# A change to a kernel

A Trainium2 kernel in Tile. Each change is traced through the code before it is run; then its result is given, and at the end why.

## The inputs

From the reference program:

~~~python
D_MODEL = 4096
BATCH = 1
SEQ = 256
DEPTH = 1
MIX_W = D_MODEL
HEAD_DIM = 128
ATTN_W = MIX_W // 2
CONV_W = MIX_W - ATTN_W
N_ATTN_HEADS = ATTN_W // HEAD_DIM
N_CONV_GROUPS = CONV_W // HEAD_DIM
BLOCK = 256
TOPK = 3
QCHUNK = 32
CONV_WIDTH = 3
NUM_BUCKETS = 32
MAX_DISTANCE = 128
EPS = 1e-6
PROJ_W = 4 * ATTN_W + 4 * CONV_W
kernel_name = "hymba_moba_shortconv_t5bias"
_drawn_inputs = setup_inputs
def setup_inputs(seed: int = 0) -> dict:
    key = jax.random.key(seed)
    ks = jax.random.split(key, 8)
    x = jax.random.normal(ks[0], (BATCH, SEQ, D_MODEL), jnp.float32)
    norm_gain = 1.0 + 0.02 * jax.random.normal(ks[1], (DEPTH, D_MODEL), jnp.float32)
    w_in = jax.random.normal(ks[2], (DEPTH, D_MODEL, PROJ_W), jnp.float32) * D_MODEL ** -0.5
    conv_w = jax.random.normal(ks[3], (DEPTH, CONV_WIDTH, CONV_W), jnp.float32) * CONV_WIDTH ** -0.5
    w_out = jax.random.normal(ks[4], (DEPTH, ATTN_W + CONV_W, D_MODEL), jnp.float32) * (ATTN_W + CONV_W) ** -0.5
    rel_bias = 0.5 * jax.random.normal(ks[5], (NUM_BUCKETS, N_ATTN_HEADS), jnp.float32)
    final_gain = 1.0 + 0.02 * jax.random.normal(ks[6], (D_MODEL,), jnp.float32)
    return {"x": x, "norm_gain": norm_gain, "w_in": w_in, "conv_w": conv_w,
            "w_out": w_out, "rel_bias": rel_bias, "final_gain": final_gain}
def setup_inputs(seed=0):
    import zlib
    import numpy as np
    out = dict(_drawn_inputs(seed))
    spreads = {}
    factors = {'norm_gain': 3.477, 'final_gain': 7.926, 'rel_bias': 5.913}
    for name, (base, spread) in spreads.items():
        noise = np.random.default_rng([zlib.crc32(name.encode()), seed]).standard_normal(out[name].shape)
        drawn = base * np.exp(spread * noise) if base else spread * noise
        out[name] = jnp.asarray(drawn.astype(out[name].dtype))
    for name, factor in factors.items():
        out[name] = (out[name] * factor).astype(out[name].dtype)
    return out
~~~

## The kernel

This version passes the check below.

~~~python
from contextlib import ExitStack
import numpy as np
import concourse.bass as bass
import concourse.tile as tile
from concourse import mybir
from concourse._compat import with_exitstack
from concourse.masks import make_identity
F32 = mybir.dt.float32
F32R = mybir.dt.float32r
BF16 = mybir.dt.bfloat16
AF = mybir.ActivationFunctionType
ALU = mybir.AluOpType
AX = mybir.AxisListType
P = 128
S = 256
D = 4096
KT = D // P
NQ = KT // 2
H = 16
HG = 4
NDP = 4
EPS = 1e-6
SCALE = 128 ** -0.5
MASKED = -1e30
B = 512
QUAD = 4 * B
WARM = 12
AHEAD = 2
RING = 3
SLOT = 4
LO = 4
HI = 2
LEAD = 2
KEPT = 13
BUCKETS = 32
COPIES = 32
EDGES = [16, 19, 21, 24, 27, 31, 35, 40, 46, 52, 59, 67, 77, 87, 99, 113]
SEVEN = frozenset((0, 2, 4, 6, 8, 10, 12))
FIRST = (1, 3, 5, 7, 0, 9, 2, 11, 4, 8, 6, 10, 13, 12, 14, 15)
USUAL = (0, 1, 2, 3, 4, 5, 6, 7, 8, 9, 10, 11, 12, 13, 14, 15)
N_PAIRS = 16
PAIRS = [x for g in range(4) for x in (((0, 1), g), ((2, 3), g))]
PAIRS += [x for g in range(4) for x in (((4, 6), g), ((7, 5), g))]
ORDERS = [FIRST] + [USUAL] * (N_PAIRS - 1) + [FIRST] + [USUAL] * (NDP - 1)
SEVENS = [SEVEN] * (N_PAIRS + NDP)
SEVENS[0] = SEVENS[N_PAIRS] = SEVEN - {0, 2, 4, 6}
SEVENS[1] = SEVEN - {0, 2}
RAISE = {(1, 1): 4, (1, 3): 6, (1, 12): 0, (1, 14): 2,
         (N_PAIRS, 6): 0, (N_PAIRS, 8): 2, (N_PAIRS, 10): 4, (N_PAIRS, 12): 6}
M_AT = {(15, 3): 1, (15, 5): 3, (15, 7): 5, (15, 8): 7, (15, 9): 0, (15, 10): 9, (15, 11): 2,
        (15, 13): 11, (15, 14): 4, (15, 15): 8, (16, 0): 6, (16, 2): 10, (16, 3): 13, (16, 5): 12,
        (16, 7): 14, (16, 9): 15}
@with_exitstack
def hymba_layer(ctx: ExitStack, tc: tile.TileContext, xT, xres, gain, w, convw, wout,
                relb, onehot, fgain, out):
    nc = tc.nc
    PSUM = bass.MemoryType.PSUM
    ps_ = ctx.enter_context(tc.tile_pool(name="ps", bufs=1, space=PSUM))
    dram = ctx.enter_context(tc.tile_pool(name="dram", bufs=1, space=bass.MemoryType.DRAM))
    const = ctx.enter_context(tc.tile_pool(name="const", bufs=1, side="left"))
    g_sb = const.tile([P, KT], F32, name="g_sb")
    ident = const.tile([P, P], F32, name="ident")
    make_identity(nc, ident)
    rT = const.tile([P, 2], F32, name="rT")
    rQ = const.tile([P, 2], F32, name="rQ")
    cw = const.tile([P, 16, 3], F32, name="cw")
    sx = const.tile([P, 2, NDP], F32, name="sx")
    ss = const.tile([P, 2, 2 * NDP], F32, name="ss")
    const.tile([P, 8], F32, name="pad")
    bias_d = dram.tile([H, COPIES, 384], F32, name="bias_d")
    m_d = dram.tile([NQ, P, 4 * P], F32, name="m_d")
    kt = ctx.enter_context(tc.tile_pool(name="kt", bufs=1, side="left"))
    wp = ctx.enter_context(tc.tile_pool(name="wp", bufs=1, side="left"))
    ep = ctx.enter_context(tc.tile_pool(name="ep", bufs=1, side="left"))
    right = ExitStack()
    pool = right.enter_context(tc.tile_pool(name="attn", bufs=1, side="right"))
    cur = {"pool": pool}
    def bank(n):
        return ps_.tile([P, 512], F32, name=f"p{n}")
    zero = pool.tile([P, 512], BF16, name="zero", tag="qk", bufs=2)
    nc.vector.memset(zero, 0.0)
    warm = bank(1)
    for _ in range(WARM):
        nc.tensor.matmul(warm, zero[:, :P], zero, start=True, stop=True)
    spare = const.tile([P, 2], F32, name="spare")
    nc.scalar.copy(spare, zero[:, :2])
    A = {}
    def operands(q):
        A[q] = kt.tile([P, 7 if q in SEVEN else 4, 2, P], F32R, name=f"k{q}")
        return A[q]
    def sums_of(c):
        for dst, a, b, op in ((4, 0, 2, ALU.subtract), (5, 4, 1, ALU.subtract),
                              (6, 3, 5, ALU.add), (0, 1, 0, ALU.subtract)):
            nc.vector.tensor_tensor(c[:, dst], c[:, a], c[:, b], op)
    def parts(dst, c):
        nc.scalar.copy(dst[:, :, 0], c)
        nc.vector.tensor_tensor(dst[:, :, 1], c, dst[:, :, 0].bitcast(F32), ALU.subtract)
    def x_load(q):
        xr = pool.tile([P, 2, S], F32, name="xr", tag="pt", bufs=4)
        nc.sync.dma_start(xr, xT[q].rearrange("p (k t) -> p k t", k=2))
        return xr
    def x_scaled(q, xr):
        c = ep.tile([P, 8, P], F32, name="c", bufs=2)
        for j in range(2):
            nc.scalar.activation(c[:, 2 * j:2 * j + 2], xr[:, j].rearrange("p (a b) -> p a b", a=2),
                                 AF.Copy, scale=g_sb[:, 2 * q + j:2 * q + j + 1])
        return c
    def x_parts(q, xr):
        dst = operands(q)
        if q in SEVENS[0]:
            c = x_scaled(q, xr)
            sums_of(c)
            parts(dst, c[:, :7])
            return
        for j in range(2):
            d, xk = dst[:, 2 * j:2 * j + 2], xr[:, j].rearrange("p (a b) -> p a b", a=2)
            g = g_sb[:, 2 * q + j:2 * q + j + 1]
            nc.scalar.activation(d[:, :, 0], xk, AF.Copy, scale=g)
            nc.vector.scalar_tensor_tensor(d[:, :, 1], xk, g, d[:, :, 0].bitcast(F32),
                                           op0=ALU.mult, op1=ALU.subtract)
    def m_load(q):
        c = ep.tile([P, 8, P], F32, name="c", bufs=2)
        nc.sync.dma_start(c[:, :4], m_d[q].rearrange("p (a b) -> p a b", a=4))
        return c
    def m_parts(q, c):
        dst = operands(q)
        if q in SEVENS[N_PAIRS]:
            sums_of(c)
            parts(dst, c[:, :7])
        else:
            parts(dst[:, :4], c[:, :4])
    def made_up(q, c):
        sums_of(c)
        parts(A[q][:, 4:7], c[:, 4:7])
        parts(A[q][:, :1], c[:, :1])
    def squares(n):
        p, t = divmod(n, 2)
        xq = pool.tile([P, 2, B], F32, name="xq", tag="qk"[t]).rearrange("p n c -> p (n c)")
        nc.sync.dma_start(xq, xres[p][:, t * 2 * B:(t + 1) * 2 * B])
        nc.scalar.activation(xq, xq, AF.Square, accum_out=sx[:, t, p:p + 1])
    def rsqrt(dst, ps, n):
        v = const.tile([P, n], F32, name="rs_v", tag=f"rs_v{n}")
        s = const.tile([P, n], F32, name="rs_s", tag=f"rs_s{n}")
        nc.vector.tensor_scalar(v, ps, 1.0 / D, EPS, op0=ALU.mult, op1=ALU.add)
        nc.scalar.activation(s, v, AF.Sqrt)
        nc.vector.reciprocal(dst, s)
        nc.vector.tensor_tensor(s, dst, dst, ALU.mult)
        nc.vector.tensor_tensor(s, s, v, ALU.mult)
        nc.vector.tensor_scalar(s, s, -0.5, 1.5, op0=ALU.mult, op1=ALU.add)
        nc.vector.tensor_tensor(dst, dst, s, ALU.mult)
    def token_scale():
        s2 = const.tile([P, 2], F32, name="s2x")
        nc.vector.tensor_reduce(s2, sx, axis=AX.X, op=ALU.add)
        rsqrt(rT, s2, 2)
        nc.vector.tensor_scalar(rQ, rT, SCALE, None, op0=ALU.mult)
    def r_(t):
        return rT[:, t:t + 1]
    def bias_rows():
        tab = pool.tile([BUCKETS + 1, H], F32, name="tab", tag="lg", bufs=2)
        nc.vector.memset(tab, MASKED)
        nc.sync.dma_start(tab[:BUCKETS], relb)
        oh = pool.tile([BUCKETS + 1, 384], F32, name="oh", tag="bt", bufs=2)
        nc.sync.dma_start(oh, onehot)
        ps = bank(5)
        nc.tensor.matmul(ps[:H, :384], tab, oh, start=True, stop=True)
        row = pool.tile([H, 384], F32, name="row", tag="lg", bufs=2)
        nc.vector.tensor_copy(row, ps[:H, :384])
        return row
    def bias_store(row):
        nc.sync.dma_start(bias_d, row[:, None, :].to_broadcast([H, COPIES, 384]))
    V, Z, Q, K, QK, SM, PT, AM, BT, MT = [{} for _ in range(10)]
    def bias_load(h):
        if h >= H:
            return
        bt = BT[h] = pool.tile([P, 384], F32, name="bt", bufs=2)
        base = bias_d.offset + h * COPIES * 384
        for a in range(0, P, COPIES):
            for c0, c1, at in ((0, S, P - 1), (S, 384, S - 1)):
                nc.sync.dma_start(bt[a:a + COPIES, c0:c1],
                                  bass.AP(tensor=bias_d.tensor, offset=base + at - a,
                                          ap=[[383, COPIES], [1, c1 - c0]]))
    def turn(h, n):
        g, c = h // HG, (h % HG) * P
        ps = bank(n)
        for i, src in enumerate((Q, K)):
            for t in range(2):
                nc.tensor.transpose(ps[:, i * S + t * P:i * S + (t + 1) * P], src[g][:, t, c:c + P], ident)
        QK[h] = pool.tile([P, 512], F32, name="qk", bufs=2)
        nc.scalar.copy(QK[h], ps)
    def scores(h, n):
        qk, bt = QK.pop(h), BT.pop(h)
        ps = bank(n)
        nc.tensor.matmul(ps[:, :S], qk[:, P:S], qk[:, S:], start=True, stop=True)
        nc.tensor.matmul(ps[:, S:384], qk[:, :P], qk[:, S:384], start=True, stop=True)
        lg = pool.tile([P, 384], F32, name="lg", bufs=2)
        nc.vector.tensor_tensor(lg, ps[:, :384], bt, ALU.add)
        bias_load(h + 2)
        st = pool.tile([P, 6], F32, name="st", bufs=5)
        for i, (a, b) in enumerate(((0, S), (S, 384))):
            nc.vector.tensor_reduce(st[:, i:i + 1], lg[:, a:b], axis=AX.X, op=ALU.max, negate=True)
            nc.scalar.activation(lg[:, a:b], lg[:, a:b], AF.Exp, bias=st[:, i:i + 1],
                                 accum_out=st[:, 2 + i:3 + i])
        nc.vector.reciprocal(st[:, 4:6], st[:, 2:4])
        SM[h] = lg, st
    def probs(h, n):
        ps = bank(n)
        lg, st = SM[h]
        for j in range(3):
            nc.tensor.transpose(ps[:, j * P:(j + 1) * P], lg[:, j * P:(j + 1) * P], ident)
        PT[h] = pool.tile([P, 2 * S], F32, name="pt", bufs=4)[:, :384]
        nc.scalar.copy(PT[h], ps[:, :384])
    def values(h, n):
        g, c = h // HG, (h % HG) * P
        v, pt = V[g][:, :, c:c + P], PT.pop(h)
        st = SM.pop(h)[1]
        ps = bank(n)
        nc.tensor.matmul(ps[:, :P], pt[:, S:], v[:, 0], start=True, stop=True)
        nc.tensor.matmul(ps[:, P:S], pt[:, :P], v[:, 0], start=True, stop=False)
        nc.tensor.matmul(ps[:, P:S], pt[:, P:S], v[:, 1], start=False, stop=True)
        AM[h] = pool.tile([P, 2, P], F32, name="am", bufs=2)
        for t in range(2):
            nc.vector.scalar_tensor_tensor(AM[h][:, t], ps[:, t * P:(t + 1) * P], st[:, 5 - t:6 - t],
                                           Z[g][:, t, c:c + P], op0=ALU.mult, op1=ALU.mult)
    def m_tile(k):
        if k % 2 == 0:
            if k < H:
                t = ep.tile([P, 8, P], F32, name="c", bufs=2)[:, :4].rearrange("p (k a) c -> p k (a c)", k=2)
            else:
                t = cur["pool"].tile([P, 2, S], F32, name="mt", bufs=2)
            MT[k // 2] = t
        return MT[k // 2][:, k % 2]
    def m_store(k):
        if k % 2:
            nc.sync.dma_start(m_d[k // 2], MT.pop(k // 2).rearrange("p k t -> p (k t)"))
    def mixed(h, n):
        am = AM.pop(h)
        ps = bank(n)
        for t in range(2):
            nc.tensor.transpose(ps[:, t * P:(t + 1) * P], am[:, t], ident)
        nc.scalar.copy(m_tile(h), ps[:, :S])
        m_store(h)
    cv = {}
    right2 = ExitStack()
    def open_conv():
        right.close()
        cur["pool"] = right2.enter_context(tc.tile_pool(name="conv", bufs=1, side="right"))
        nc.sync.dma_start(cw, convw)
    def conv(k, n):
        j = (k % 4) * P
        s, b = cv["s"][:, :, j:j + P], cv["b"][:, :, j:j + P]
        ps = bank(n)
        for t in range(2):
            nc.tensor.transpose(ps[:, t * P:(t + 1) * P], s[:, t], ident)
        for t in range(2):
            nc.tensor.transpose(ps[:, S + t * P:S + (t + 1) * P], b[:, t], ident)
        y = cur["pool"].tile([P, S], F32, name="y", bufs=2)
        nc.scalar.activation(y, ps[:, :S], AF.Copy, scale=cw[:, k, 2:3])
        for i in (1, 2):
            nc.vector.scalar_tensor_tensor(y[:, i:], ps[:, :S - i], cw[:, k, 2 - i:3 - i], y[:, i:],
                                           op0=ALU.mult, op1=ALU.add)
        nc.vector.tensor_tensor(m_tile(16 + k), ps[:, S:], y, ALU.mult)
        m_store(16 + k)
    ENDS = ((3, 1, 1, "v"), (2, 1, 0, "e"), (4, 0, 0, "u"), (8, 0, 1, "w"))
    def early(acc):
        e, v, u, w_ = (ep.tile([P, B], F32, name=f"e{i}") for i in range(4))
        nc.scalar.copy(e, acc[1])
        nc.vector.tensor_tensor(v, acc[6], e, ALU.add)
        nc.vector.tensor_tensor(u, acc[7], v, ALU.add)
        nc.vector.tensor_tensor(v, acc[5], v, ALU.subtract)
        nc.vector.tensor_tensor(w_, acc[5], u, ALU.subtract)
        return {"e": e, "v": v, "u": u, "w": w_}
    def scaled(es, rows):
        for _, t, n, name in ENDS:
            nc.scalar.activation(es[name], es[name], AF.Copy, scale=rows[n][:, t:t + 1])
    def scaled(e, r):
        nc.scalar.activation(e, e, AF.Copy, scale=r)
    def two_done(dsts, rows):
        acc, es = cur["acc"], cur["es"]
        for b_, t, n, name in ENDS:
            nc.vector.scalar_tensor_tensor(dsts[n][:, t], acc[b_], rows[n][:, t:t + 1], es[name],
                                           op0=ALU.mult, op1=ALU.add)
    def qk_end(g):
        Q[g], K[g] = (pool.tile([P, 2, B], F32, name=x) for x in "qk")
        two_done((Q[g], K[g]), (rQ, rT))
    def vz_end(g):
        V[g], Z[g] = (pool.tile([P, 2, B], F32, name=x, tag=y) for x, y in ("vq", "zk"))
        two_done((V[g], Z[g]), (rT, rT))
        nc.scalar.activation(Z[g], Z[g], AF.Silu)
    def hc_end(g):
        if g == 0:
            open_conv()
        h, s = cur["pool"].tile([P, 2, B], F32, name="ch", tag="hz"), cur["pool"].tile([P, 2, B], F32, name="s")
        cv["s"] = s
        two_done((h, s), (rT, rT))
        nc.vector.tensor_tensor(s, s, h, ALU.mult)
    def zb_end(g):
        z, b = cur["pool"].tile([P, 2, B], F32, name="cz", tag="hz"), cur["pool"].tile([P, 2, B], F32, name="b")
        cv["b"] = b
        two_done((z, b), (rT, rT))
        nc.scalar.activation(z, z, AF.Silu)
        nc.vector.tensor_tensor(b, b, z, ALU.mult)
    fin = {}
    def open_out():
        right2.close()
        fin["pool"] = ctx.enter_context(tc.tile_pool(name="fin", bufs=1, side="right"))
        fin["hg"] = fin["pool"].tile([P, 2, D], F32, name="hg")
        out_load(0)
    def out_load(p):
        nc.sync.dma_start(fin["hg"][:, :, 2 * p * B:2 * (p + 1) * B], xres[p].rearrange("p (t f) -> p t f", t=2))
    def gain_load(p):
        gf = fin["gf"] = ep.tile([P, 8, P], F32, name="c", bufs=2).rearrange("p n c -> p (n c)")
        nc.sync.dma_start(gf, bass.AP(tensor=fgain.tensor, offset=fgain.offset + p * 2 * B,
                                      ap=[[0, P], [1, 2 * B]]))
    def row_of(p, t, n):
        c = 2 * p + n
        return fin["hg"][:, t, c * B:(c + 1) * B]
    def out_early(p, acc):
        v, u = (ep.tile([P, B], F32, name=f"e{i}") for i in range(2))
        x11, x12, x21, x22 = row_of(p, 1, 0), row_of(p, 1, 1), row_of(p, 0, 0), row_of(p, 0, 1)
        nc.scalar.copy(v, acc[1])
        nc.vector.tensor_tensor(x11, x11, v, ALU.add)
        nc.vector.tensor_tensor(v, acc[6], v, ALU.add)
        nc.vector.tensor_tensor(u, acc[7], v, ALU.add)
        nc.vector.tensor_tensor(v, acc[5], v, ALU.subtract)
        nc.vector.tensor_tensor(x12, x12, v, ALU.add)
        nc.vector.tensor_tensor(x21, x21, u, ALU.add)
        nc.vector.tensor_tensor(u, acc[5], u, ALU.subtract)
        nc.vector.tensor_tensor(x22, x22, u, ALU.add)
        gain_load(p)
    def out_end(p, ts=(1, 0), accs=(2, 3, 4, 8)):
        for b_, t, n, _ in ENDS:
            if t not in ts or b_ not in accs:
                continue
            hh = row_of(p, t, n)
            nc.vector.tensor_tensor(hh, cur["acc"][b_], hh, ALU.add)
            sq = ep.tile([P, B], F32, name=f"e{2 + n}")
            nc.scalar.activation(sq, hh, AF.Square, accum_out=ss[:, t, 2 * p + n:2 * p + n + 1])
            nc.vector.tensor_tensor(hh, hh, fin["gf"][:, n * B:(n + 1) * B], ALU.mult)
    def finish(t):
        s2 = const.tile([P, 1], F32, name="s2", bufs=2)
        nc.vector.tensor_reduce(s2, ss[:, t], axis=AX.X, op=ALU.add)
        rf = const.tile([P, 1], F32, name="rf", bufs=2)
        rsqrt(rf, s2, 1)
        for n, (a, b) in enumerate(((0, 512), (512, 1024), (1024, 2048), (2048, 3072), (3072, 4096))):
            row = fin["hg"][:, t, a:b]
            if n == 2:
                nc.scalar.activation(row, row, AF.Copy, scale=rf)
            else:
                nc.vector.tensor_scalar(row, row, rf, None, op0=ALU.mult)
            nc.sync.dma_start(out[t * P:(t + 1) * P, a:b], row)
    quads = [(p, i, q) for p, order in enumerate(ORDERS) for i, q in enumerate(order)]
    raws, xrs, halves, sums, kept_at = {}, {}, {}, {}, []
    def load(n):
        if n >= len(quads):
            return
        p, i, q = quads[n]
        raw = raws[n] = wp.tile([P, QUAD], F32, name="raw", bufs=AHEAD + 1)
        src = w[n] if n < w.shape[0] else wout[n - w.shape[0]]
        if p == 0:
            if i == 0:
                nc.scalar.dma_start(g_sb, gain)
                xr = xrs[q] = pool.tile([P, 2, S], F32, name="xr", tag="pt", bufs=4)
                for j, engine in enumerate((nc.sync, nc.scalar)):
                    engine.dma_start(xr[:, j], xT[q][:, j * S:(j + 1) * S])
            else:
                xrs[q] = x_load(q)
        if n < LEAD:
            for j in range(4):
                nc.sync.dma_start(raw[:, j * B:(j + 1) * B], src[:, j * B:(j + 1) * B])
        else:
            nc.sync.dma_start(raw, src)
    def units_of(n):
        p, i, q = quads[n]
        if q in SEVENS[p]:
            return [(n, "raw", 1, (((1, 1),), ((6, 3),), ((3, 2),))),
                    (n, "sum", 0, (((4, 5),), ((0, 7),))),
                    (n, "sum", 2, (((5, 6),), ((2, 4),)))]
        a, b = (((1, 3), (0, 8)), ((1, 2), (0, 4))), (((3, 3), (2, 8)), ((3, 2), (2, 4)))
        if n < LEAD or p == N_PAIRS + NDP - 1 and i >= KEPT:
            return [(n, "raw", 0, a), (n, "raw", 2, b)]
        return [(n, "raw", 0, a + b)]
    units = [u for n in range(len(quads)) for u in units_of(n)]
    def split(u):
        n, kind, at, products = units[u]
        first = u == 0 or units[u - 1][0] != n
        p, i, q = quads[n]
        if first:
            load(n + AHEAD)
            if p == 0:
                x_parts(q, xrs.pop(q))
            if q in SEVENS[p]:
                raw = raws[n].rearrange("p (b c) -> p b c", b=4)
                t = sums[n] = wp.tile([P, 4, B], F32, name="sum")
                nc.vector.tensor_tensor(t[:, :2], raw[:, 1:3], raw[:, :1].to_broadcast([P, 2, B]), ALU.add)
                nc.vector.tensor_tensor(t[:, 2], t[:, 0], raw[:, 2], ALU.add)
                nc.vector.tensor_tensor(t[:, 3], t[:, 2], raw[:, 3], ALU.add)
        src = raws[n] if kind == "raw" else sums[n].rearrange("p b c -> p (b c)")
        m = len(products) * B
        src = src[:, at * B:at * B + m]
        if p == N_PAIRS + NDP - 1 and i >= KEPT:
            spot = USUAL[2 * len(kept_at):]
            kept_at.append(u)
            hi, lo = (kt.tile([P, 7 if k in SEVEN else 4, 2, P], F32R, name=f"k{k}")
                      .rearrange("p n h c -> p (n h c)") for k in spot[:2])
        else:
            hi = wp.tile([P, SLOT * B], F32R, name="hi", bufs=RING)
            lo = wp.tile([P, SLOT * B], F32R, name="lo", bufs=RING)
        step = B if n < LEAD else min(m, LO * B)
        for a in range(0, m, step):
            half = step if step < 2 * HI * B else HI * B
            for b in range(a, a + step, half):
                nc.scalar.copy(hi[:, b:b + half], src[:, b:b + half])
            c = slice(a, a + step)
            nc.vector.tensor_tensor(lo[:, c], src[:, c], hi[:, c].bitcast(F32), ALU.subtract)
        halves[u] = hi, lo
    def tasks_of(p):
        t = {}
        def put(at, f, *a):
            t.setdefault(at, []).append((f, a))
        if p < 8 and p % 2:
            for j, (at, banks) in enumerate(zip(((4, 7, 14), (6, 10, 17), (9, 13, 20), (12, 16, 23)),
                                                ((1, 7, 5), (6, 1, 6), (5, 7, 7), (6, 1, 5)))):
                for f, a_, n in zip((turn, scores, probs), at, banks):
                    put(a_, f, p // 2 * HG + j, n)
        elif 2 <= p <= 8:
            for j, (at, banks) in enumerate(zip(((4, 8), (8, 12), (12, 16), (16, 20)),
                                                ((1, 7), (6, 5), (1, 7), (6, 5)))):
                for f, a_, n in zip((values, mixed), at, banks):
                    put(a_, f, (p - 2) // 2 * HG + j, n)
        elif p == N_PAIRS + 1:
            put(8, nc.scalar.activation, spare[:, :1], ss[:, 0, :1], AF.Sqrt)
        elif p in (10, 12, 14):
            for j in range(4):
                put(4 + 5 * j, conv, (p - 10) // 2 * 4 + j, (1, 6, 7, 5)[j])
        return t
    ENDERS = ([x for g in range(4) for x in ((qk_end, g), (vz_end, g))]
              + [x for g in range(4) for x in ((hc_end, g), (zb_end, g))])
    m_order = list(M_AT.values())
    m_raw = {}
    acc = {}
    for n in range(AHEAD):
        load(n)
    split(0)
    split(1)
    last_seven = [max(i for i, q in enumerate(o) if q in SEVENS[p]) for p, o in enumerate(ORDERS)]
    plan = {}
    for u, (n, kind, at, products) in enumerate(units):
        for pr in products:
            for a_, b_ in pr:
                plan.setdefault((quads[n][0], b_), []).append((u, a_))
    first_of = {pb: x[0] for pb, x in plan.items()}
    last_of = {pb: x[-1] for pb, x in plan.items()}
    def block(u, hi, lo, b0, a_, b_):
        p, i, q = quads[units[u][0]]
        h_, l_ = hi[:, b0 * B:(b0 + 1) * B], lo[:, b0 * B:(b0 + 1) * B]
        s0, s1 = first_of[p, b_] == (u, a_), last_of[p, b_] == (u, a_)
        if s0:
            acc[b_] = bank(b_)
        a, b = A[q][:, a_, 0], A[q][:, a_, 1]
        nc.tensor.matmul(acc[b_], a, h_, start=s0, stop=False)
        nc.tensor.matmul(acc[b_], b, h_, start=False, stop=False)
        nc.tensor.matmul(acc[b_], a, l_, start=False, stop=s1)
    behind, tasks, kept, raised = None, {}, [], {}
    for u, (n, kind, at, products) in enumerate(units):
        p, i, q = quads[n]
        if u + 2 < len(units):
            split(u + 2)
        start_of_quad = u == 0 or units[u - 1][0] != n
        end_of_quad = u + 1 == len(units) or units[u + 1][0] != n
        if start_of_quad and i == 0:
            behind, tasks = None, {}
            if p == N_PAIRS:
                behind = 0
                tasks = {5 + 5 * j: [(conv, (12 + j, (1, 6, 7, 5)[j]))] for j in range(4)}
                tasks[22] = [(open_out, ())]
            elif p > N_PAIRS:
                out_load(p - N_PAIRS)
        hi, lo = halves.pop(u)
        late = u in kept_at
        if late:
            kept.append((u, hi, lo, products))
        for b0, pr in enumerate(products):
            for a_, b_ in pr:
                if late and b_ in (3, 2):
                    continue
                block(u, hi, lo, b0, a_, b_)
                if behind is not None:
                    behind += 1
                    for f, args in tasks.pop(behind, []):
                        f(*args)
        if not end_of_quad:
            continue
        if p == 0:
            if 4 <= i < 4 + 2 * NDP:
                squares(i - 4)
            if i == 0:
                row = bias_rows()
            if i == 12:
                token_scale()
        if p == 1 and i in (0, 4, 5):
            if i:
                bias_load(i - 4)
            else:
                bias_store(row)
        if i == last_seven[p]:
            assert not tasks
            behind, tasks = 0, tasks_of(p)
            if p < N_PAIRS:
                es = cur["es"] = early(acc)
                rows = (rQ if p < 8 and p % 2 == 0 else rT, rT)
                for j, (_, t, c, name) in enumerate(ENDS):
                    tasks.setdefault(5 + 3 * j, []).append((scaled, (es[name], rows[c][:, t:t + 1])))
            else:
                out_early(p - N_PAIRS, acc)
        if (p, i) in M_AT:
            if not m_raw:
                m_raw[M_AT[p, i]] = m_load(M_AT[p, i])
            at = m_order.pop(0)
            assert at == M_AT[p, i]
            m_parts(at, m_raw.pop(at))
            if m_order:
                m_raw[m_order[0]] = m_load(m_order[0])
        if (p, i + 1) in RAISE:
            q = RAISE[p, i + 1]
            raised[q] = x_load(q) if p < N_PAIRS else m_load(q)
        if (p, i) in RAISE:
            q = RAISE[p, i]
            made_up(q, x_scaled(q, raised.pop(q)) if p < N_PAIRS else raised.pop(q))
        if i == NQ - 1:
            assert not tasks, (p, tasks)
            cur["acc"] = dict(acc)
            if p < N_PAIRS:
                ENDERS[p][0](ENDERS[p][1])
            elif p < N_PAIRS + NDP - 1:
                out_end(p - N_PAIRS)
    out_end(NDP - 1, (0,))
    finish(0)
    for acc_ in (3, 2):
        for u, hi, lo, products in kept:
            for b0, pr in enumerate(products):
                for a_, b_ in pr:
                    if b_ == acc_:
                        block(u, hi, lo, b0, a_, b_)
        out_end(NDP - 1, (1,), (acc_,))
    finish(1)
_OUTS = [((S, D), "float32")]
def _layout(x, norm_gain, w_in, conv_w, w_out, rel_bias, final_gain):
    def blocks(src, order, c1, c2):
        b1, b2 = src[:, :, c1:c1 + B], src[:, :, c2:c2 + B]
        return [np.concatenate((b2[2 * q], b1[2 * q], b2[2 * q + 1], b1[2 * q + 1]), axis=1) for q in order]
    w = w_in[0].reshape(KT, P, 4 * 4096)
    w_quads = []
    for p, ((c1, c2), g) in enumerate(PAIRS):
        w_quads += blocks(w, ORDERS[p], c1 * 2048 + g * B, c2 * 2048 + g * B)
    w_quads = np.stack(w_quads)
    wo = w_out[0].reshape(KT, P, D)
    wo_quads = []
    for p in range(NDP):
        wo_quads += blocks(wo, ORDERS[N_PAIRS + p], 2 * p * B, (2 * p + 1) * B)
    wo_quads = np.stack(wo_quads)
    dist = 255 - np.arange(384)
    bucket = np.where(dist < 0, BUCKETS,
                      np.where(dist < 16, dist, 15 + np.searchsorted(EDGES, dist, side="right")))
    onehot = (bucket[None, :] == np.arange(BUCKETS + 1)[:, None]).astype(np.float32)
    return {
        "xT": x[0].T.reshape(NQ, 2, P, S).transpose(0, 2, 1, 3).reshape(NQ, P, 2 * S),
        "xres": x[0].reshape(2, P, NDP, 2 * B).transpose(2, 1, 0, 3).reshape(NDP, P, 4 * B),
        "gain": norm_gain[0].reshape(KT, P).T,
        "w": w_quads,
        "convw": conv_w[0].reshape(3, 16, P).transpose(2, 1, 0),
        "wout": wo_quads,
        "relb": rel_bias,
        "onehot": onehot,
        "fgain": final_gain,
    }
def kernel(**inputs):
    import concourse.bacc as _bacc
    from concourse.bass_utils import run_bass_kernel_spmd as _run
    laid = _layout(**{k: np.asarray(v) for k, v in inputs.items()})
    nc = _bacc.Bacc("TRN2", target_bir_lowering=False, num_devices=1,
                    dynamic_dma_scratch_size=1024)
    arrays, args = {}, []
    for name, a in laid.items():
        a = np.ascontiguousarray(a)
        arrays[f"in_{name}_dram"] = a
        args.append(nc.dram_tensor(f"in_{name}_dram", a.shape, mybir.dt.from_np(a.dtype),
                                   kind="ExternalInput").ap())
    for i, (shape, dtype) in enumerate(_OUTS):
        dt = mybir.dt.from_np(np.dtype(dtype))
        args.append(nc.dram_tensor(f"out_{i}_dram", shape, dt, kind="ExternalOutput").ap())
    with tile.TileContext(nc) as tc:
        hymba_layer(tc, *args)
    r = _run(nc, [arrays], core_ids=[0])
    return r.results[0]["out_0_dram"][None]
~~~

## The check

Each version is built for the chip and then run in the instruction-level simulator with its race detector on. The run must end, and the outputs must be finite and agree with the reference within bounds. A version can fail by a data race, a semaphore race, a deadlock, NaN or inf, wrong values, a read of memory that it has not written, or a refusal by the build. The simulator fills memory that was never written with NaN and refuses most reads of bytes that still belong to an earlier tile. Tile gives a tile its slot at its first write; tiles of one tag take their slots in the order in which the code first writes them, while other ready work may be reordered; a deadlock over slots is found when the kernel is built.

## Change 1, to the kernel above

~~~diff
--- before.py
+++ after.py
@@ -30,6 +30,7 @@
 SLOT = 4
 LO = 4
 HI = 2
+AHEAD_HI = 8
 LEAD = 2
 KEPT = 13
 BUCKETS = 32
@@ -450,16 +451,18 @@
                 plan.setdefault((quads[n][0], b_), []).append((u, a_))
     first_of = {pb: x[0] for pb, x in plan.items()}
     last_of = {pb: x[-1] for pb, x in plan.items()}
-    def block(u, hi, lo, b0, a_, b_):
+    def block(u, hi, lo, b0, a_, b_, what="hl"):
         p, i, q = quads[units[u][0]]
         h_, l_ = hi[:, b0 * B:(b0 + 1) * B], lo[:, b0 * B:(b0 + 1) * B]
         s0, s1 = first_of[p, b_] == (u, a_), last_of[p, b_] == (u, a_)
         if s0:
             acc[b_] = bank(b_)
         a, b = A[q][:, a_, 0], A[q][:, a_, 1]
-        nc.tensor.matmul(acc[b_], a, h_, start=s0, stop=False)
-        nc.tensor.matmul(acc[b_], b, h_, start=False, stop=False)
-        nc.tensor.matmul(acc[b_], a, l_, start=False, stop=s1)
+        if "h" in what:
+            nc.tensor.matmul(acc[b_], a, h_, start=s0, stop=False)
+            nc.tensor.matmul(acc[b_], b, h_, start=False, stop=False)
+        if "l" in what:
+            nc.tensor.matmul(acc[b_], a, l_, start=False, stop=s1)
     behind, tasks, kept, raised = None, {}, [], {}
     for u, (n, kind, at, products) in enumerate(units):
         p, i, q = quads[n]
@@ -479,11 +482,14 @@
         late = u in kept_at
         if late:
             kept.append((u, hi, lo, products))
-        for b0, pr in enumerate(products):
-            for a_, b_ in pr:
-                if late and b_ in (3, 2):
-                    continue
-                block(u, hi, lo, b0, a_, b_)
+        todo = [(b0, a_, b_) for b0, pr in enumerate(products) for a_, b_ in pr
+                if not (late and b_ in (3, 2))]
+        g = AHEAD_HI if len(products) > 2 and not late else 1
+        for j0 in range(0, len(todo), g):
+            for x in todo[j0:j0 + g] if g > 1 else ():
+                block(u, hi, lo, *x, what="h")
+            for x in todo[j0:j0 + g]:
+                block(u, hi, lo, *x, what="l" if g > 1 else "hl")
                 if behind is not None:
                     behind += 1
                     for f, args in tasks.pop(behind, []):
~~~

### Trace

1. The diff, hunk by hunk.
- Hunk 1 adds the constant `AHEAD_HI = 8`.
- Hunk 2 gives `block` an argument `what`. The two matmuls on `h_` run under "h", the one on `l_` under "l". The lines `if s0: acc[b_] = bank(b_)` stay outside both conditions. It touches the PSUM tags `p1` to `p8` of pool `ps` (`bufs=1`), the dict `acc`, the `hi`/`lo` rings and `A[q]`.
- Hunk 3 builds `todo`, picks `g`, and for `g > 1` calls `block` once with "h" for the whole group and once more with "l". The counter `behind` and the tasks stay in the second loop.

2. Which units get `g = 8`? The test is `len(products) > 2 and not late`.
- First seven-unit: `(((1, 1),), ((6, 3),), ((3, 2),))` has length 3, so `g = 8`, and `todo = [(0,1,1), (1,6,3), (2,3,2)]`.
- The two "sum" units have length 2, so `g = 1` and `what="hl"`, as before.
- Plain quad with `n >= LEAD`: `a + b` has length 4, `todo` holds 8 entries, one group.
- Units with `n < LEAD`, and late units, have length 2 and keep "hl". The tail loop calls `block` with the default.

3. Does `s0` change between the two calls? It is `first_of[p, b_] == (u, a_)`, which depends on `u`, `a_`, `b_` alone. For a block that opens a bank inside a `g = 8` unit, `s0` is true on the "h" call and true again on the "l" call. Both calls run `acc[b_] = bank(b_)`, and `bank` returns `ps_.tile([P, 512], F32, name=f"p{n}")`, a new tile each time.

4. Where does an opening block fall in a `g = 8` unit?
- p = 0: `FIRST` begins 1, 3, 5, 7, 0, 9, 2, 11, 4, 8 and `SEVENS[0]` is {8, 10, 12}. Quad n = 0 (q = 1) is below `LEAD`; its units open banks 3, 8, 2, 4 with "hl", one tile each. Quads n = 2 to 8 are plain with `g = 8` and open nothing. Quad n = 9 is q = 8, a seven: unit u = 4 + 7 = 11 holds `(1, 1)`, the first product on bank 1. Here `s0` is true with `g = 8`.
- p = 1: n = 16, q = 0, `SEVENS[1] = SEVEN - {0, 2}`, so a plain unit with `g = 8`; `(1,3), (0,8), (1,2), (0,4)` all open their banks there. Bank 1 opens at q = 4 the same way.
- p = 2 onward with `USUAL` and q = 0 in `SEVEN`: banks 1, 3, 2 open in the first unit, bank 8 at q = 1.
The first doubled tile is thus bank 1 at u = 11.

5. Unit 11 by hand.
- "h" pass, `(0,1,1)`: tile T1 = `bank(1)`. `matmul(acc[b_], a, h_, start=s0, stop=False)` with start true, then `matmul(acc[b_], b, h_, start=False, stop=False)`. T1 holds `a·hi + b·hi`. Banks 3 and 2 get their hi products on their existing tiles.
- "l" pass, `(0,1,1)`: `acc[1]` is replaced by T2 = `bank(1)`. Its first write is `matmul(acc[b_], a, l_, start=False, stop=s1)`, and `s1` is false since q = 10 and 12 follow.
- T1 has no further accessor. Nothing names it after the dict entry is overwritten.

6. Does the second tile deadlock over its slot? Tag `p1` has one slot. T2 gets it at its first write, once T1 is released; T1's accessors are two matmuls that precede it on TensorE and need only `hi` and `A[8]`. No cycle forms. T2 therefore takes the one slot of tag `p1`, the same physical bank T1 had. PSUM use does not grow.

7. What does the first write of T2 do? The Trainium skill, "PSUM — Partial Sum Buffer", states that a matmul without the first flag adds where the written-bit is set and overwrites where it is clear, that the bits belong to physical PSUM so aliasing tensors share them, and that the last flag has no effect on them. T1's start matmul cleared bank 1's bits and set them for all 512 columns and all four quadrants (output `[128, 512]`). Between that and T2's write, the only TensorE work is hi products on banks 3 and 2, so no start touches bank 1. The bits are set, and the `start=False` matmul accumulates: it takes the present contents of the bank and adds `a·lo`.

8. Who wrote those contents under T2's name? No one. T2 was created one line earlier and the accumulating matmul is its first access. The bytes it adds onto were written as T1. Arithmetically the sum would be right, since the slot is the same and T1's partial sum is exactly what is wanted; wrong values do not follow from this. But the simulator follows the written-bits and refuses a read of bytes that still belong to an earlier tile, and an accumulate onto set bits consumes the old bytes. The printed lines show no check of the builder on a tile whose first matmul lacks `start`, so a refusal at build is not derived here. The access is of the refused kind, on every schedule.

9. Is anything met earlier? Units u = 4 to 10 run the new order without opening a bank. For u = 4 (q = 5) the hi pass goes to banks 3, 8, 2, 4, 3, 8, 2, 4 with two matmuls each, then the lo pass in the same order. All carry `start=False` onto tiles already started in u = 0; the order of addends changes only fp32 rounding. `hi` and `lo` are written in full by `split(u)` before, four blocks of 512 in a `SLOT * B` tile. These trips are sound.

10. Start and stop order within a bank. In a plain unit bank 3 is met by `a_ = 1` and then `a_ = 3`. The start is on the hi matmul of the first, the first write of the pass. The stop is on the lo matmul of `last_of`, and the lo pass keeps `todo` order, so it remains the final write. At p = 1, u of n = 16, however, the tile is swapped after four hi matmuls per bank have landed on the old tile, which repeats step 8 on banks 3, 8, 2, 4.

11. Tasks. `behind += 1` runs once per `todo` entry in the second loop, so the counts and both `assert not tasks` lines are unchanged. Tasks use banks 1, 5, 6, 7 after `early(acc)` has read them, following `last_seven[p]`; the remaining plain units write only 3, 8, 2, 4. The tasks now sit among lo matmuls, with Tile ordering their tiles. In p = 16 the `conv` tasks at 5, 10, 15, 20 and `open_out` at 22 fall within the first three quads (4 + 4, 4 + 4, 8), ahead of the first seven at i = 9. No conflict arises from the move.

12. Rings. `hi` and `lo` keep `bufs=RING` = 3 with `split(u + 2)` issued before unit u's matmuls; each unit still reads only its own pair, and no allocation in SBUF was added or removed.

13. Weighing. Deadlock, space, task placement and flag order close. The one fault is the repeated `acc[b_] = bank(b_)` on the "l" call, which makes a fresh tile begin with an accumulating matmul over bytes of the previous tile. It is certain, first at u = 11 on bank 1, and recurs in every later pair. The pass would need the simulator to treat that accumulate as no read, in which case the values would agree. The forecast is a stop on reading PSUM bytes that belong to an earlier tile.

Verdict before the run: it reads memory that it has not written, or goes out of bounds (chance of passing: 14 in 100).

### Result

The version read memory that it had not written, or went out of bounds.

~~~text
RuntimeError: Attempt to read data for psum tensor p1_543 (id: 8) accessed memory that's potentially conflicting with
  - p1_536 (line 80, id: 7)
~~~

## Trying a fix

Steps 3, 5 and 8 found this fault. The tensor read, `p1_543`, is the second `bank(1)` tile, made by the "l" call, and `p1_536` is the first, made by the "h" call. The repair must create the tile once per opening block, on the call that carries `start=s0`.

~~~diff
--- before.py
+++ after.py
@@ -456,5 +456,5 @@
         h_, l_ = hi[:, b0 * B:(b0 + 1) * B], lo[:, b0 * B:(b0 + 1) * B]
         s0, s1 = first_of[p, b_] == (u, a_), last_of[p, b_] == (u, a_)
-        if s0:
+        if s0 and "h" in what:
             acc[b_] = bank(b_)
         a, b = A[q][:, a_, 0], A[q][:, a_, 1]
~~~

Every block gets its hi call before its lo call, so the lo matmul now lands on the tile that the start matmul opened, and calls with "hl" act as before. The stop stays on the last lo write, since `todo` keeps its order. No tile is added. What remains is a fault hidden until now: earlier hi matmuls open banks 6, 3 or 8 ahead of the tasks, or changed rounding. Steps 11 and 12 make both unlikely. Chance of passing: 88 in 100.

The patched version passed the check.

The run confirms one tile per opening block; the patched version was not run on a chip. The patch cures the fault and gives up nothing: the matmuls and their order stay, and only the second tile is gone. The forecast is wrong in "banks 6": bank 6 opens in a "sum" unit of two products, so `g` is 1 there. Changed rounding belongs to step 9, not to "Steps 11 and 12". The tail loop uses the default "hl" and needs no mend.

## Why change 1 failed

The Trainium skill, "PSUM — Partial Sum Buffer", states that a matmul without the first flag adds where the written-bit is set. Before the change, `block` ran once per product, so each new tile's first matmul carried `start=s0` with `s0` true. After it, the "l" call made a tile whose first matmul carried `start=False`.

By the same page, the bits belong to the physical bank, so a trn2 chip would add onto the wanted partial sum. Only the checker objects (not run on a chip).

The trace in hindsight. The forecast before the first run was right, and by the real cause. Step 3 found the second `bank(b_)` call, step 4 placed the first case on bank 1, and step 8 decided it.

Step 11 is false in "(4 + 4, 4 + 4, 8)". At p = 16 the quads start at n = 256, above `LEAD`, so each of the first three is one unit of 8 blocks (8, 8, 8). The total of 24 stands.

Step 7 is inexact in "the only TensorE work is hi products on banks 3 and 2". The matmul on `b` and `h_` also falls between the start matmul and the first write of T2, and it writes bank 1. It carries `start=False`, so the conclusion that no start touches bank 1 holds.

Step 8 left open whether the build would refuse, and step 13 whether the simulator would treat the accumulate as no read. The first result settles both doubts: the build accepts a tile whose first matmul lacks `start`, and the simulator counts the accumulate as a read. Step 10 names the same fault at p = 1, and the patched version's pass shows no second fault behind it.

To carry over. When a helper that opens a PSUM tile on a group's first product is split into several calls, check that the tile is allocated in one call only. Check also that each new tile's first matmul carries the start flag.
